# A change to a kernel

A Trainium2 kernel in raw Bass for eight cores. Each change is traced through the code before it is run; then its result is given, and at the end why.

## The inputs

From the reference program:

~~~python
D_MODEL = 2048
BATCH = 16
SEQ = 256
DEPTH = 1
DEC_BATCH = 8
DEC_SEQ = 1024
PAST_LEN = 512
GRID_W = 64
N_HEADS = 16
N_KV_HEADS = 4
HEAD_DIM = 128
ROPE_THETA = 10000.0
Q_BLOCK = 128
N_RET_HEADS = 8
RET_KEY_DIM = 128
RET_VAL_DIM = 256
RET_CHUNK = 128
D_FF = ((8 * D_MODEL // 3 + 255) // 256) * 256
EPS = 1e-6
ATTN_Q = N_HEADS * HEAD_DIM
ATTN_KV = N_KV_HEADS * HEAD_DIM
RET_QK = N_RET_HEADS * RET_KEY_DIM
RET_V = N_RET_HEADS * RET_VAL_DIM
IN_SPLITS = (ATTN_Q, ATTN_KV, ATTN_KV, RET_QK, RET_QK, RET_V, RET_V, D_MODEL, D_MODEL)
IN_OFFSETS = tuple(sum(IN_SPLITS[:i + 1]) for i in range(len(IN_SPLITS) - 1))
N_IN = sum(IN_SPLITS)
kernel_name = 'hybrid_gqa_retention_prefix_dit_step'
def setup_inputs(seed: int = 0) -> dict:
    key = jax.random.key(seed)
    ks = jax.random.split(key, 32)
    f32 = jnp.float32
    def nrm(k, shape, scale):
        return jax.random.normal(k, shape, f32) * scale
    base_decay = jnp.log(2.0 ** (5.0 + jnp.arange(N_RET_HEADS, dtype=f32)) - 1.0)
    return {
        'x_prompt': nrm(ks[0], (BATCH, SEQ, D_MODEL), 1.0),
        'x_sample': nrm(ks[1], (DEC_BATCH, DEC_SEQ, D_MODEL), 1.0),
        'cache_attn_k': nrm(ks[2], (DEC_BATCH, DEPTH, PAST_LEN, N_KV_HEADS, HEAD_DIM), 1.0),
        'cache_attn_v': nrm(ks[3], (DEC_BATCH, DEPTH, PAST_LEN, N_KV_HEADS, HEAD_DIM), 1.0),
        'state_ret_fwd': nrm(ks[4], (DEC_BATCH, DEPTH, N_RET_HEADS, RET_KEY_DIM, RET_VAL_DIM), 0.5),
        'state_ret_bwd': nrm(ks[5], (DEC_BATCH, DEPTH, N_RET_HEADS, RET_KEY_DIM, RET_VAL_DIM), 0.5),
        'c': nrm(ks[6], (DEC_BATCH, D_MODEL), 1.0),
        'c_ctx': nrm(ks[7], (D_MODEL,), 1.0),
        'norm_attn': 1.0 + nrm(ks[8], (DEPTH, D_MODEL), 0.01),
        'norm_ffn': 1.0 + nrm(ks[9], (DEPTH, D_MODEL), 0.01),
        'w_mod': nrm(ks[10], (DEPTH, D_MODEL, 6 * D_MODEL), 0.5 * D_MODEL ** -0.5),
        'b_mod': nrm(ks[11], (DEPTH, 6 * D_MODEL), 0.01),
        'w_in': nrm(ks[12], (DEPTH, D_MODEL, N_IN), D_MODEL ** -0.5),
        'q_norm': 1.0 + nrm(ks[13], (DEPTH, HEAD_DIM), 0.01),
        'k_norm': 1.0 + nrm(ks[14], (DEPTH, HEAD_DIM), 0.01),
        'ret_decay_fwd': base_decay[None, :] + nrm(ks[15], (DEPTH, N_RET_HEADS), 0.01),
        'ret_decay_bwd': base_decay[None, :] + nrm(ks[16], (DEPTH, N_RET_HEADS), 0.01),
        'ret_norm': 1.0 + nrm(ks[17], (DEPTH, RET_V), 0.01),
        'w_branch_attn': nrm(ks[18], (DEPTH, ATTN_Q, D_MODEL), ATTN_Q ** -0.5),
        'w_branch_ret': nrm(ks[19], (DEPTH, RET_V, D_MODEL), RET_V ** -0.5),
        'w_out': nrm(ks[20], (DEPTH, D_MODEL, D_MODEL), D_MODEL ** -0.5),
        'w_ffn_gate': nrm(ks[21], (DEPTH, D_MODEL, D_FF), D_MODEL ** -0.5),
        'w_ffn_up': nrm(ks[22], (DEPTH, D_MODEL, D_FF), D_MODEL ** -0.5),
        'w_ffn_down': nrm(ks[23], (DEPTH, D_FF, D_MODEL), D_FF ** -0.5),
        'final_norm': 1.0 + nrm(ks[24], (D_MODEL,), 0.01),
    }
~~~

## The kernel

This version passes the check below. Parts that the changes do not touch are left out, as marked.

~~~python
import itertools
import math
from contextlib import ExitStack
import numpy as np
import concourse.bass as bass
import concourse.mybir as mybir
from concourse.bass_utils import run_bass_kernel_spmd
F32 = mybir.dt.float32
BF16 = mybir.dt.bfloat16
I32 = mybir.dt.int32
AF = mybir.ActivationFunctionType
ALU = mybir.AluOpType
# ... lines 13 to 17 left out
NT = 12
# ... lines 19 to 26 left out
TILES = {
    "w_mod": [(0, 16, 256 * i, 256) for i in range(48)],
    "w_in": _w_in_tiles(),
# ... lines 30 to 36 left out
def win_idx(c0):
    if c0 < 3072:
        return 2 * (c0 // 512)
    return 12 + (c0 - 3072) // 256
def tile_offsets(name):
    offs, o = [], 0
    for (_, nk, _, nc_) in TILES[name]:
# ... lines 44 to 46 left out
def pack_weight(name, W):
    W = np.asarray(W, dtype=np.float32)
    if name == "w_in":
# ... lines 50 to 61 left out
class Plan:
    def __init__(self):
# ... lines 64 to 67 left out
        self.held = set()
        self.rot = 0
        self.nload = [0] * 11
# ... lines 71 to 74 left out
    def add(self, *item):
        self.items.append(item)
# ... lines 77 to 84 left out
    def pool(self, lst, v=1, a=0, hold=False):
        while lst[self.rot % len(lst)] in self.held:
            self.rot += 1
        i = lst[self.rot % len(lst)]
        self.rot += 1
        if hold:
            self.held.add(i)
        return self.bank(i, v, a)
    def load(self, name, idx, s=None):
# ... lines 94 to 96 left out
        ld = Load()
        self.nload[s] += 1
        ld.s, ld.val, ld.name, ld.idx, ld.after = s, 16 * self.nload[s], name, idx, self.slot_reader[s]
        ld.early = 0
        self.add("wload", ld)
        return ld
    def pair(self, name, i0, s0=None):
        return [self.load(name, i0 + i, None if s0 is None else s0 + i) for i in range(2)]
    def read(self, ld, u):
        self.slot_reader[ld.s] = u
    def read_early(self, ld):
        self.nearly += 1
        ld.early = self.nearly
        self.slot_reader[ld.s] = self.nearly
    def add_slot(self, s):
        self.wlist.insert(self.wrot, s)
def weave(main, main_total, fill, fill_total):
    want, got, alive = 0.0, 0.0, True
    for w in main:
        want += w / main_total * fill_total
        while alive and got < want:
            c = next(fill, None)
            if c is None:
                alive = False
            else:
                got += c
    if alive:
        for _ in fill:
            pass
ALLB = [0, 1, 2, 3, 4, 5, 6, 7]
NPT = 26
CHAIN_W = 7 * 1.4 + 4 * 0.8 + 3 * 0.8 + 6 * 3.5 + 3 * 1.0
def make_plan():
    P = Plan()
    modq = [c + 8 * i for c in range(8) for i in range(2)] + list(range(16, 48))
    P.mod = {}
    P.xtr = {}
    nstart = [0]
    def mod_step(u, s):
        cblk = modq.pop(0)
        ld = P.load("w_mod", cblk, s)
        P.add("mod", cblk, ld, u)
        P.read(ld, u)
        P.mod[cblk] = u
    def start_slot():
        n = nstart[0]
        nstart[0] += 1
        return (4, 5, 6, 0, 1)[n % 5] if n < 10 else (4, 5, 6)[n % 3]
    def x_trans(t):
        P.xtr[t] = (P.bank(6, 0, 1), P.bank(7, 1, 0))
        P.add("xtrans", t, *P.xtr[t])
    P.add("setup")
    for t in range(4):
        P.add("xload", t)
    P.add("xnorm", 0)
    for t in range(8):
        if t + 1 < 8:
            P.add("xnorm", t + 1)
        if t + 4 < 8:
            P.add("xload", t + 4)
        x_trans(t)
        mod_step(P.bank(t % 4), start_slot())
    kpair = P.pair("w_in", win_idx(2048), 7)
    P.add("tabs")
    KO = 6
    kuse = [None] * 8
    def mods_to(n):
        while 48 - len(modq) < n:
            mod_step(P.bank(6 + len(modq) % 2), start_slot())
    vpair = None
    mods_to(2)
    P.add("modulate", 0)
    for c in range(8):
        if c < 7:
            mods_to(2 * c + 4)
            P.add("modulate", c + 1)
        if c == 6:
            vpair = P.pair("w_in", win_idx(2560), 0)
            for t in range(8, 10):
                P.add("xload", t)
# ... lines 177 to 182 stand in the diff
            P.read(ld, kuse[t])
# ... lines 184 to 190 stand in the diff
            (P.kuse if role == "k" else P.quse[role])[t // 2] = u
            P.add("ztrans", i, t, u, role)
        for t in tiles:
            if t < pre:
                u = kuse[t]
            else:
                u = P.pool(banks, 1, 1, hold=True)
                for k0 in range(0, 16, step):
                    P.add("pmm", pair, t, u, k0, step)
                    if k0 + step < 16:
                        yield 0.216 * step
                    if k0 + 2 * step == 16 and scaled is not None and t % 2 == 1:
                        z_trans(scaled[0], scaled[1], P.pool(banks))
                        scaled = None
                        yield 0.45
                    if k0 + 2 * step == 16 and ready is not None and t % 2 == 0:
                        P.add("zrstd", ready[0] // 2)
                        rated = True
                P.held.discard(u.b)
                for ld in pair:
                    P.read(ld, u)
            if scaled is not None and t % 2 == 1:
                z_trans(scaled[0], scaled[1], P.pool(banks))
                scaled = None
            if ready is not None and t % 2 == 0:
                if not rated:
                    P.add("zrstd", ready[0] // 2)
                rated = False
                for a in range(2):
                    P.add("zscale", ready[0] + a, ready[1] + a, role)
                scaled, ready = ready, None
# ... lines 222 to 232 stand in the diff
        yield 1.0
        for a in range(2):
            P.add("zscale", ready[0] + a, ready[1] + a, role)
        yield 1.0
        z_trans(ready[0], ready[1], P.pool(banks))
        yield 0.45
    P.rot = 6
    kg = proj_gen(kpair, range(8), "k", ALLB, pre=KO, step=16)
    P.vuse = {}
    def v_tile(t):
        onact = t % 2 == 0 or t >= 8
        u = P.pool(ALLB, 1 if t >= 8 or not onact else 0, 1 if onact else 0)
        P.vuse[t] = u
# ... lines 246 to 256 stand in the diff
                P.add("xnorm", tt)
                P.add("xload", tt + 2)
        if t == 3:
            for tt in (8, 9):
                x_trans(tt)
            mod_step(P.pool(ALLB), 4)
        if t == 4:
            for tt in (10, 11):
                P.add("xnorm", tt)
        if t == 6:
            for tt in (10, 11):
# ... lines 268 to 294 stand in the diff
    P.osn = {}
    def attn_gen():
        units = []
        for g in range(4):
            for hl in range(4):
                for qi in range(2):
                    ents = [("S", g, hl, qi, kt) for kt in list(range(8)) + list(range(12, 16))]
                    if qi == 0:
                        ents += [("P", g, hl, 0, j) for j in range(2)]
                    units.append(ents)
        steps = [e for ents in units for e in ents]
        suse = {}
        pt_reader = {}
        pvq, delayed = [], []
        nmm = [0]
        def emit_score(ix):
            kind, g, hl, qi, kt = steps[ix]
            suse[ix] = P.bank(ix % 3, 0, 1)
            P.score_last[g] = suse[ix]
            P.add("score", kind, g, hl, qi, kt, suse[ix])
        def quad_items(g, hl, blk, kts, ixs):
            un = nun[0]
            nun[0] += 1
            uses = [P.bank(3), P.bank(4)]
            P.ounit[un] = uses
            for i in range(4):
                for e, ix in enumerate(ixs):
                    yield ("mm", (uses[i // 2], i, e, len(ixs), ix % NPT, kts(i)[e], g, suse[ix]))
                if i % 2 == 1:
                    yield ("nrm", (un, i // 2, uses[i // 2]))
            for ix in ixs:
                pt_reader[ix % NPT] = uses[1]
            yield ("out", (un, 4 * g + hl, blk, uses))
        def run_item(kind, x):
            if kind == "mm":
                P.add("pv", *x)
                nmm[0] -= 1
            elif kind == "nrm":
                P.add("nrm", *x)
            else:
                delayed.append([3, x])
        def pop(n):
            while pvq and n > 0:
                kind, x = pvq.pop(0)
                run_item(kind, x)
                n -= kind == "mm"
            while pvq and pvq[0][0] != "mm":
                run_item(*pvq.pop(0))
        def tick():
            for d_ in delayed:
                d_[0] -= 1
            while delayed and delayed[0][0] <= 0:
                un, head, blk, uses = delayed.pop(0)[1]
                u = P.pool([5, 6, 7])
                P.osn[un] = u
                P.add("oout", un, head, blk, uses, u)
        emit_score(0)
        emit_score(1)
        ix = 0
        for ents in units:
            ne = len(ents)
            for e in range(ne):
                if ix + 2 < len(steps):
                    emit_score(ix + 2)
                P.add("exp", ix % NPT, suse[ix], pt_reader.get(ix % NPT))
                pop(-(-nmm[0] // (ne - e)))
                tick()
                ix += 1
                yield 1.0
            ixs = list(range(ix - ne, ix))
            g, hl, qi = ents[0][1:4]
            kts = list(range(8)) + list(range(12, 16))
            new = list(quad_items(g, hl, qi, lambda i: kts, ixs[0:12]))
            if qi == 0:
                new += list(quad_items(g, hl, 2, lambda i: [8 + 2 * (i // 2) + j for j in range(2)], ixs[12:14]))
            pvq.extend(new)
            nmm[0] = sum(1 for k_, _ in pvq if k_ == "mm")
        while pvq:
            pop(6)
            tick()
            yield 0.5
        while delayed:
            tick()
            yield 0.5
    P.vr = {}
    def v_gen(h, s, banks, step):
        ld = P.load("w_in", win_idx(5120 + 256 * h), s)
        for t in range(NT):
            onact = t % 2 == 0
            u = P.pool(banks, int(not onact), int(onact), hold=True)
            for k0 in range(0, 16, step):
                P.add("rvmm", ld, t, u, k0, step)
                if k0 + step < 16:
                    yield 0.109 * step
            P.held.discard(u.b)
            P.read(ld, u)
            P.vr[h, t] = (u, onact)
            P.add("rvout", h, t, u, onact)
            yield 0.109 * step
    def v01():
        P.add("decay", nz[0])
        for h in range(2):
            for x in v_gen(h, 2 + h, [5, 6, 7], 8):
                yield x
            if len(modq):
                mod_step(P.pool([5, 6, 7]), 4)
# ... lines 401 to 416 stand in the diff
    P.add("ret0", P.ounit[P.nunits - 1][1])
    RB = [0, 1, 5]
    nu = [nun[0]]
    nbo = [0]
    P.kr, P.qr, P.kz, P.sg = {}, {}, {}, {}
    P.ns = [0]
    P.sfb, P.sbb = {}, {}
    P.scs, P.head, P.oq = {}, {}, {}
    P.ont_reader = {}
    def bo_bank():
        i = (2, 3, 6)[nbo[0] % 3]
        nbo[0] += 1
        return P.bank(i)
    def rproj_gen(h):
        ld = P.load("w_in", win_idx(3072 + 256 * h))
        for nb in range(3):
            u = P.pool(RB, 0, 1)
            P.kr[h, nb] = u
            P.add("rk", h, nb, ld, u)
            yield 3.46
            u = P.pool(RB, 1, 1)
            P.qr[h, nb] = u
            P.add("rq", h, nb, ld, u)
            P.read(ld, u)
            yield 3.46
        if h == 0:
            P.add("build_dc")
        if h >= 2:
            for x in v_gen(h, None, RB, 16):
                yield x
        for c6 in range(2):
            u = P.pool(RB, 1, 1)
            P.kz[h, c6] = u
            P.add("kz", h, c6, u)
            yield 0.4
        ld = P.load("w_in", win_idx(7168 + 256 * h))
        for e in range(2):
            for nb in range(3):
                u = P.pool(RB, 0, 1)
                P.sg[h, e, nb] = u
                P.add("rg", h, e, nb, ld, u)
                P.read(ld, u)
                yield 3.46
    def rproj_time(h):
        return 12 * 3.46 + 0.8 + (20.9 if h >= 2 else 0.0)
    held_last = []
    def chain_gen(h):
        def umm(c, c2):
            u = P.bank((4, 7)[nu[0] % 2])
            nu[0] += 1
            P.add("umm", h, c, c2, u)
            return u
        def state_copies(c, c2):
            P.ns[0] += 2
            P.sfb[h, c], P.sbb[h, c2] = P.ns[0] - 1, P.ns[0]
            return P.ns[0]
        n0 = state_copies(0, 7)
        P.add("state0", h, n0)
        uprev = None
        for i in range(7):
            u = umm(i, 7 - i)
            before = P.ns[0] if i == 0 else nlast
            nlast = state_copies(i + 1, 6 - i)
            P.add("lstep", h, i, u, uprev, before)
            uprev = u
            yield 1.4
            if i == 2 and held_last:
                held_last.pop()()
                yield 0.8
            if i in (1, 2, 3, 4):
                s, j = (i - 1) // 2, (i - 1) % 2
                c0 = 8 + 2 * s
                if j == 0:
                    u = umm(c0, c0 + 1)
                    nsp = state_copies(c0 + 1, c0)
                    P.add("pstep0", h, s, u, nsp)
                    pfirst = u
                else:
                    u = umm(c0 + 1, c0)
                    P.add("pstep1", h, s, u, nsp, pfirst)
# ... lines 497 to 533 left out
    for _ in rproj_gen(0):
        pass
# ... lines 536 to 545 left out
    P.mTn, P.tbx = {}, {}
    P.ba, P.br = {}, {}
    P.op_last = None
# ... lines 549 to 552 left out
    def gate(kind, b, cg):
        ld = P.load("w_in", win_idx((9216 if kind == "a" else 11264) + 256 * cg))
# ... lines 555 to 560 left out
    P.gate = {}
# ... lines 562 to 575 left out
    def C_gen(b, late):
# ... lines 577 to 581 left out
        for kind, cg in order:
            for _ in (gate(kind, b, cg) if kind in "ar" else branch(kind, b, cg, 1 if late and cg == 1 else 0)):
# ... lines 584 to 586 left out
    P.sqn = {}
    nsq = [0]
    def out_proj(b):
        for n in range(4):
            ws = P.pair("w_out", 2 * n)
# ... lines 592 to 600 left out
        P.sqn[b] = nsq[0]
    P.h2tr = {}
    P.h2_reader = {}
# ... lines 604 to 620 left out
    def firstc(n):
        for _ in range(n):
            next(c0)
# ... lines 624 to 628 left out
    for _ in range(2):
        next(c0)
# ... lines 631 to 635 left out
    for v_ in c0:
        pass
    P.w9 = P.nload[9]
    P.add_slot(9)
    for b in range(3):
        if b > 0:
            tl = tail_steps(b - 1)
            next(tl)
            for v_ in C_gen(b, False):
                if v_ is not None and v_[1] >= 1:
                    next(tl, None)
# ... lines 647 to 655 left out
    P.merge_tb = ntb[0]
    P.add("load_bcf", P.op_last)
    P.add("load_bcg", 1, 2, ntb[0])
    P.hid = {}
    P.ysq = {}
    def ffn_up(b, tl):
        for ti in range(22):
# ... lines 663 to 673 left out
            if tl is not None and ti >= 1:
                next(tl, None)
# ... lines 676 to 710 left out
    P.w10 = P.nload[10]
    P.add_slot(10)
    for b in range(3):
        tl = None
        if b == 0:
            tl = tail_steps(2)
            next(tl)
# ... lines 718 to 728 left out
class NS:
    pass
# ... lines 731 to 753 left out
def pe_program(nc, T, S, P):
# ... lines 755 to 766 left out
    def xtrans(t, ua, ub):
# ... lines 768 to 770 left out
        for k8, u in enumerate((ua, ub)):
# ... lines 772 to 786 left out
    def pmm(pair, t, u, k0, n):
        if k0 == 0:
            bank_free(u)
        for k in range(k0, k0 + n):
            slot_full(pair[k // 8])
            h_ready(pe, S, t, k)
            ins = mm(pbk[u.b][:], lhsT=hT[:, k, t * 128:(t + 1) * 128], rhs=wv(pair[k // 8], 8, 512)[:, k % 8, :], start=k == 0, stop=k == 15)
        if k0 + n == 16:
            ins.then_inc(S.full[u.b], 1)
    def ztrans(i, t, u, role):
# ... lines 797 to 803 left out
    def vtile(pair, t, u, onact):
        pmm(pair, t, u, 0, 16)
# ... lines 806 to 889 left out
    def umm(h, c, c2, u):
        bank_free(u)
        for j, cc in enumerate((c, c2)):
# ... lines 893 to 972 left out
    def h2trans(b, t, ua, ub):
        pe.wait_ge(S.xnn, 4 * b + t + 1)
        for k8, u in enumerate((ua, ub)):
# ... lines 976 to 1023 left out
def act_program(nc, T, S, P):
# ... lines 1025 to 1075 left out
    def zfront(i, t, u, role):
# ... lines 1077 to 1086 left out
    def vtile(pair, t, u, onact):
# ... lines 1088 to 1208 left out
def dve_program(nc, T, S, P):
    dve = Seq(nc.vector)
    pbk, hT = T.pbk, T.hT
    step = Count()
# ... lines 1213 to 1226 left out
    def rsqrt(v, n, last):
        x_, h_, y_, u_ = v[:, 0:n], v[:, n:2 * n], v[:, 2 * n:3 * n], v[:, 3 * n:4 * n]
        TS(u_.bitcast(I32), x_.bitcast(I32), 1, None, ALU.arith_shift_right).then_inc(S.vstep, 1)
        k = step.up()
        TS(h_, x_, -0.5, None, ALU.mult).then_inc(S.vstep, 1)
        kh = step.up()
        dve.wait_ge(S.vstep, k)
        TS(y_.bitcast(I32), u_.bitcast(I32), -1.0, 1597463007.0, ALU.mult, ALU.add).then_inc(S.vstep, 1)
        k = step.up()
        for r in range(3):
            dve.wait_ge(S.vstep, k)
            TT(u_, y_, y_, ALU.mult).then_inc(S.vstep, 1)
            dve.wait_ge(S.vstep, step.up())
            TT(u_, u_, h_, ALU.mult).then_inc(S.vstep, 1)
            dve.wait_ge(S.vstep, step.up())
            ins = STT(y_, u_, 1.5, y_, ALU.add, ALU.mult)
            if r < 2 or last is None:
                ins.then_inc(S.vstep, 1)
                k = step.up()
# ... lines 1246 to 1300 left out
    def zfront(i, t, u, role):
        tab, ni = (T.ktab, 1) if role == "k" else (T.qtab, 0)
# ... lines 1303 to 1312 left out
        if t < 8:
            TT(u3, z3, tab[:, 0, t, :].unsqueeze(1).to_broadcast([128, 4, 128]), ALU.mult).then_inc(S.vstep, 1)
            step.up()
# ... lines 1316 to 1321 left out
            step.up()
# ... lines 1323 to 1325 left out
            step.up()
# ... lines 1327 to 1330 left out
    def zscale(i, t, role):
# ... lines 1332 to 1340 left out
        if role == "k" and t >= 8:
            dve.wait_ge(S.zsc, i + 1)
            TT(u3, u3, rv, ALU.mult).then_inc(S.kraw, 1)
    def ztrans(i, t, u, role):
        bank_full(u)
        dst = T.kT if role == "k" else T.qT[role % 2]
        if role == 0:
# ... lines 1348 to 1350 left out
    def vtile(pair, t, u, onact):
# ... lines 1352 to 1361 left out
    def nrm(un, j, u):
# ... lines 1363 to 1368 left out
        dve.wait_ge(S.vstep, step.up())
# ... lines 1370 to 1431 left out
    def stats(h, cp, u):
# ... lines 1433 to 1436 left out
        k = [step.up(), step.up()]
        for e2 in range(2):
            dve.wait_ge(S.vstep, k[e2])
            nc.vector.bn_aggr(out=T.mv[:, i, e2, :], in_=T.stt[:, i, e2, :]).then_inc(S.vstep, 1)
            ka = step.up()
        dve.wait_ge(S.vstep, ka)
        TS(T.nw[:, i, 0:2].unsqueeze(2), T.mv[:, i, :, 1:2], EPS, None, ALU.add).then_inc(S.vstep, 1)
        kstat[i] = step.up()
# ... lines 1445 to 1512 left out
    def row_rstd(ts, nsq):
# ... lines 1514 to 1516 left out
        dve.wait_ge(S.vstep, step.up())
        TS(T.nw4[:, 0:n], T.nw4[:, 0:n], 1.0 / D, EPS, ALU.mult, ALU.add).then_inc(S.vstep, 1)
        dve.wait_ge(S.vstep, step.up())
# ... lines 1520 to 1553 left out
    def y_out(b, ts):
        row_rstd(ts, P.ysq[b, 3, ts[-1]])
        dve.wait_ge(S.bcf_in, 16)
        for i, t in enumerate(ts):
# ... lines 1558 to 1605 left out
def sp_program(nc, T, S, P):
# ... lines 1607 to 1624 left out
    def zscale(i, t, role):
        if role == "k" and t >= 8:
            sp.wait_ge(S.kraw, nk.up())
            dma(out=T.nk_d[(t - 8) * 128:(t - 7) * 128, :], in_=T.ut[i % 4][:]).then_inc(S.nk_out[i % 4], 16)
    def vtile(pair, t, u, onact):
# ... lines 1630 to 1637 left out
    def ret0(last):
# ... lines 1639 to 1641 left out
        for i, d in enumerate((T.sf_d, T.sb_d)):
            dma(out=T.S32[:, i, :], in_=d[0, :, :]).then_inc(S.st_in[i], 16)
    def states_out(h, n, u0, u1):
        sp.wait_ge(S.states, n)
        if h + 1 < 8:
            for i, d in enumerate((T.sf_d, T.sb_d)):
                dma(out=T.S32[:, i, :], in_=d[h + 1, :, :]).then_inc(S.st_in[i], 16)
        for s, u in enumerate((u0, u1)):
            sp.wait_ge(S.vdone[u.b], u.vdone)
            for i, d in enumerate((T.nsf_d, T.nsb_d)):
# ... lines 1652 to 1667 left out
    def load_or0():
        pass
# ... lines 1670 to 1731 left out
def build():
    nc = bass.Bass("TRN2", target_bir_lowering=False)
    T, S = NS(), NS()
    def din(name, shape):
        return nc.dram_tensor(name, list(shape), F32, kind="ExternalInput").ap()
    def dout(name, shape):
        return nc.dram_tensor(name, list(shape), F32, kind="ExternalOutput").ap()
# ... lines 1739 to 1754 left out
    def weight(nm, idx):
        (_, nk, _, nc_) = TILES[nm][idx]
# ... lines 1757 to 1778 left out
    def at(name, off, shape, dt):
        assert off % 32 == 0 and BASE + off + size(shape, dt) <= END, (name, off)
        cnt[0] += 1
        return nc.alloc_sbuf_tensor_at(f"sb_{name}_{cnt[0]}", list(shape), dt, offset=BASE + off)
# ... lines 1783 to 1815 left out
    T.wsl += [r(f"wsl{4 + i}", kb, [128, 4096], BF16) for i, kb in enumerate((112, 43, 54, 74, 82, 108, 68))]
# ... lines 1817 to 1839 left out
    T.vr = [r(f"vr{i}", 54 + 6 * i, [128, NT, 256], BF16) for i in range(2)]
# ... lines 1841 to 1843 left out
    T.kzf = r("kzf", 76, [128, NT, 128], BF16)
    T.kzb = r("kzb", 79, [128, NT, 128], BF16)
    T.Sfb = r("Sfb", 82, [128, NT, 256], BF16)
    T.Sbb = r("Sbb", 88, [128, NT, 256], BF16)
# ... lines 1848 to 1887 left out
        P = make_plan()
        P.x_reader = {t: P.xtr[t - 2][1] for t in (2, 3, 4, 5, 6, 7, 10, 11)}
        P.ta_reader = {}
# ... lines 1891 to 1898 left out
        P.junk_reader = {(b, i): P.h2tr[b - 1, 2 + i][1] for b in (1, 2) for i in range(2)}
# ... lines 1900 to 1935 left out
def kernel(x_prompt, x_sample, cache_attn_k, cache_attn_v, state_ret_fwd, state_ret_bwd, c, c_ctx,
           norm_attn, norm_ffn, w_mod, b_mod, w_in, q_norm, k_norm, ret_decay_fwd, ret_decay_bwd,
# ... lines 1938 to 1943 left out
    shared = {
        "ctab": ctab, "rtab": rtab, "rope": rope, "fnr": f(final_norm),
        "qkn": f(np.concatenate([np.asarray(q_norm[0], np.float32), np.asarray(k_norm[0], np.float32)])),
        "w_mod": pack_weight("w_mod", w_mod[0]), "w_in": pack_weight("w_in", w_in[0]),
# ... lines 1948 to 1973 left out
    res = run_bass_kernel_spmd(nc, in_maps, core_ids=list(range(8)))
# ... lines 1975 to 1991 left out
~~~

## The check

Each version is built for the chip and then run in the instruction-level simulator with its race detector on. The run must end, and the outputs must be finite and agree with the reference within bounds. A version can fail by a data race, a semaphore race, a deadlock, NaN or inf, wrong values, a read of memory that it has not written, or a refusal by the build. The simulator fills memory that was never written with NaN and refuses most reads of bytes that still belong to an earlier tile.

## Change 1, to the kernel above

~~~diff
--- before.py
+++ after.py
@@ -177,6 +177,7 @@
         for t in range(KO):
             if c == 0:
                 kuse[t] = P.bank(t, 1, 1)
+                P.held.add(t)
             P.add("pmm", kpair, t, kuse[t], 2 * c, 2)
     for t in range(KO):
         for ld in kpair:
@@ -184,7 +185,7 @@
     nz = [0]
     P.ztr = {}
     P.kuse, P.quse = {}, [{} for _ in range(4)]
-    def proj_gen(pair, tiles, role, banks, pre=0, mods=(), step=4):
+    def proj_gen(pair, tiles, role, banks, pre=0, mods=(), step=4, mslots=(4,)):
         ready, rated, scaled = None, False, None
         def z_trans(i, t, u):
             P.ztr[i // 2] = u
@@ -222,11 +223,13 @@
             i = nz[0]
             nz[0] += 1
             P.add("zfront", i, t, u, role)
+            if t < pre:
+                P.held.discard(u.b)
             if t % 2 == 1:
                 ready = (i - 1, t - 1)
             yield 0.216 * step
             if t in mods and len(modq):
-                mod_step(P.pool(banks), 4)
+                mod_step(P.pool(banks), mslots[mods.index(t) % len(mslots)])
                 yield 0.8
         yield 1.2
         P.add("zrstd", ready[0] // 2)
@@ -246,11 +249,8 @@
         P.add("vtile", vpair, t, u, onact)
         for ld in vpair:
             P.read(ld, u)
-    kdone = False
     for t in range(8):
-        for _ in range(3):
-            if not kdone and next(kg, "done") == "done":
-                kdone = True
+        next(kg)
         v_tile(t)
         if t == 1:
             for tt in (8, 9):
@@ -268,27 +268,40 @@
                 x_trans(tt)
             for k in range(16):
                 P.add("modulate_p", k)
-    for _ in kg:
-        pass
-    mod_step(P.pool(ALLB), 4)
-    P.q0first = P.nload[2]
     q0pair = P.pair("w_in", win_idx(0), 2)
     P.add("cache", P.slot_reader[5])
+    next(kg)
+    next(kg)
+    mod_step(P.pool(ALLB), 6)
     kg2 = proj_gen(kpair, range(8, 12), "k", ALLB, step=16)
+    qpairs = [None, None, None, None]
     for t in range(8, 12):
+        v_tile(t)
+        if t == 8:
+            next(kg)
+        if t == 9:
+            next(kg, None)
+            next(kg, None)
         next(kg2, None)
-        v_tile(t)
-    for _ in kg2:
-        pass
+    qpairs[1] = P.pair("w_in", win_idx(512), 0)
     mod_step(P.pool(ALLB), 4)
     P.ckuse = {}
-    q0 = proj_gen(q0pair, range(NT), 0, ALLB, mods=(1, 3, 5, 7, 9, 11), step=16)
-    for n_, _ in enumerate(q0):
+    q0banks = list(ALLB)
+    q0 = proj_gen(q0pair, range(NT), 0, q0banks, mods=(1, 3, 5, 7, 9, 11), step=16, mslots=(7, 8, 4))
+    next(kg2)
+    next(q0)
+    next(kg2)
+    next(q0)
+    next(kg2)
+    next(q0)
+    next(kg2)
+    for n_ in range(3, 18):
+        next(q0)
         if n_ in (8, 10, 12, 14):
             c = (n_ - 8) // 2
             P.ckuse[c] = P.pool(ALLB)
             P.add("cktrans", c, P.ckuse[c])
-    qpairs = [None, P.pair("w_in", win_idx(512), 0), None, None]
+    q0banks[:] = [5, 6, 7]
     nun = [0]
     P.score_last = {}
     P.ounit = {}
@@ -401,16 +414,22 @@
                 yield 0.8
     P.add("rtab")
     attn = attn_gen()
+    for _ in range(3):
+        for _ in range(2):
+            next(attn)
+        next(q0)
+    next(q0)
+    qpairs[2] = P.pair("w_in", win_idx(1024), 2)
     for g in range(4):
+        if g == 1:
+            qpairs[3] = P.pair("w_in", win_idx(1536), 0)
         if g < 3:
             fill = proj_gen(qpairs[g + 1], range(NT), g + 1, [5, 6, 7], mods=(0, 1, 3, 5, 6, 8, 10), step=4)
             ft = 12 * 3.46 + 6 * 0.45 + 7 * 0.8 + 3.2
-            n = 96 if g == 0 else 104
+            n = 90 if g == 0 else 104
             weave(itertools.islice(attn, n), n, fill, ft)
         else:
             weave(attn, 104 + 8, v01(), 2 * 20.9 + 1.6)
-        if g < 2:
-            qpairs[g + 2] = P.pair("w_in", win_idx(512 * (g + 2)), 2 - 2 * (g % 2))
     assert not modq
     P.nunits = nun[0]
     P.nzall = nz[0]
~~~

### Trace

1. The hunks, in order.
- `P.held.add(t)` for `kuse` banks 0 to 5. It is matched by `if t < pre: P.held.discard(u.b)` after `zfront`.
- `proj_gen` gains `mslots`, so the mod weights of q0 go to slots 7, 8 and 4.
- The V loop takes one `next(kg)` per tile instead of three.
- `P.q0first` is removed. `q0pair` (slots 2, 3) and `cache` are emitted earlier, and one mod moves to slot 6.
- `kg` drains inside the v tiles 8 and 9. `kg2` drains inside the start of q0.
- `qpairs[1]` (slots 0, 1) loads before q0. `q0banks` is cut to [5, 6, 7] afterwards, in place.
- Six attention steps run among q0's last items. `qpairs[2]` and `qpairs[3]` load at new points, and `n` is 90 for g = 0.

2. Generator lengths. With `step=16` a tile has no inner yield, because `k0 + step < 16` is false at k0 = 0, and neither `k0 + 2 * step == 16` branch fires. `kg` therefore yields 8 times for its tiles, then after 1.2, 1.0, 1.0 and 0.45, which is 12. The bare calls are 8 in the loop, 2 before the mod and 1 at t == 8, which makes 11. The two with a default make 13, which reaches the end. No StopIteration escapes, and all of `kg` is emitted.

3. `kg2` has 4 tiles and 4 tail yields, 8 in all. There are 4 calls in the loop and 4 bare calls around q0. The last yield follows its `z_trans`, so nothing is lost.

4. `q0` has 12 tiles, 6 mod yields and 4 tail yields, 22 in all. The calls are 3, then 15 for `range(3, 18)`, then 3 and 1, again 22. Call 18 ends the mod of tile 11; call 20 emits `zrstd`, call 21 `zscale`, call 22 the last `z_trans`. The indices 8, 10, 12 and 14 for `cktrans` are all inside the range, so `ckuse` 0 to 3 are set before attention.

5. Can a V tile get a bank whose K projection is not yet read? That would deadlock: PE would wait in `bank_free` while DVE or ACT waited for a full bank ahead of the `zfront`. By hand from rot = 6:
- t=0: zfront 0, V in bank 6. t=1: V in bank 7.
- t=2: held is {3, 4, 5}, V in bank 0. t=3: z_trans in 1, V in 2, mod in 3, after zfront 3 has released 3.
- t=4: V in bank 4, released just before. t=5: z_trans meets bank 5 held and skips to 6, zfront 5 releases 5, V in 7.
- t=6: K in 0, V in 1. t=7: K in 2, z_trans in 3, V in 4.
Each reuse follows the earlier use's consumer in plan order. `while lst[self.rot % len(lst)] in self.held` always finds a free bank, and held is empty after tile 5.

6. The old code's three calls per V tile let K run ahead. With one call, is K's last pair late for kg2? The `i` values are 0..7 from kg, 8..11 from kg2, then 12 on. zrstd 3 is emitted by the second call before the mod, zscale 6, 7 at t == 8 before kg2's zfront 8, and z_trans of pair 3 at t == 9 before zfront 9. `T.ut[i % 4]` for i = 10 needs tile 6 scaled, and zscale 6 has been emitted. This is the same distance as inside one generator.

7. The crossing from kg2 to q0 differs. Order: kg2 tail yield, zfront 12, zrstd 5, zfront 13, zscale 10 and 11, the mod, z_trans of pair 5, then tile 2 with zrstd 6, zscale 12 and 13, zfront 14. Within one generator, zfront 12 would follow zrstd 5 and zscale 10, 11. Does a buffer collide? `ut` is four deep: 10, 11, 12 and 13 are distinct, and pair 4 was scaled and its raw K store emitted at kg2's tile 10. zfront 14 reuses the buffer of 10 after pair 5 is scaled and its raw K store emitted. The squares' buffer is in left-out `zfront` and `zrstd` lines, so its depth cannot be read. zrstd numbers still rise 3, 4, 5, 6, and zscale still rises, so `dve.wait_ge(S.zsc, i + 1)` keeps its meaning. This stays a residual risk, with no printed line that fails.

8. Raw K output: `TT(u3, u3, rv, ALU.mult).then_inc(S.kraw, 1)` and `sp.wait_ge(S.kraw, nk.up())` run in zscale order 8, 9, 10, 11 on both queues. SP meets v tile 10 before zscale 8 and 9, which only delays it, since their producers precede in plan order. No cycle is seen.

9. Mod slots. Slot 7 (74 KB) and slot 8 (82 KB) held `kpair`. Its last reader is kg2's tile 11, recorded by `P.read(ld, u)`, and the first q0 mod load comes after it, so `ld.after` names that use. Slot 6 follows its own start-up mods. The printed later tenants of those bytes, for example `vr0` at 54 or `Sfb` at 82, are written far later. Buffers whose addresses are left out, if written behind a PE result issued after the mod, are ordered by PE completing matmuls in program order, as the Trainium skill's TensorE page states.

10. Mod count. 8 with the x tiles, to 16 in modulate, 1 at t == 3, then 2, 6 in q0, 7 in each of three fills, 2 in v01: 16 + 1 + 2 + 6 + 21 + 2 = 48. `assert not modq` holds. `mods.index(t) % 3` gives slots 7, 8, 4, 7, 8, 4.

11. Weight pairs. `qpairs[1]` in slots 0, 1 follows v tile 11, the last reader of `vpair`. `qpairs[2]` in slots 2, 3 follows q0's tile 11. `qpairs[3]` in slots 0, 1 is emitted after weave has drained the g = 0 fill. All get the right `slot_reader`. The first `q0pair` has no earlier reader of slots 2 and 3, so any guard for an older tenant is in left-out lines. It now also precedes a slot-4 load that used to delay it.

12. `P.q0first` is removed. No printed line reads it, and slot 2 is not loaded earlier, so it was 0. A use in the left-out DMA program would fail the build; that cannot be seen.

13. Attention overlap. Six attention calls emit scores 0 to 7, all "S" with qi = 0. The last q0 pair is prompt tiles 10 and 11, needed first by the "P" entries at ix = 12, 13. Banks: scores use 0 to 2 and the last z_trans uses 5 to 7. 6 + 90 = 96 steps, so the later 104, 104 and 112 still fit.

14. Weighing. Counts, banks, slots and orders close. The riskiest new access is zfront 12 ahead of zrstd 5 and zscale 10, 11, closed for `ut` by `T.ut[i % 4]` but not for the squares. Next come the early slot-2 load and the removed name. The forecast is a pass, with moderate confidence.

Verdict before the run: it passes the check (chance of passing: 64 in 100).

### Result

The version passed the check. It also gave the right result on a Trainium2 chip.

## Why change 1 passed

A near version deadlocked:

~~~text
DeadlockException: Deadlock detected!
simulate(): machine quiescent with 5 timeline(s) still parked — deadlock:
  Core 0: DVE waits for PE, PE waits for DVE.
  Core 0: DVE is stuck at I-25582 (EventSemaphore, just before kernel.py:1238): psum_full5 (Sem105) is 1 and must be >= 2. PE I-1181 (Matmult, kernel.py:818) would add 1, but comes 9 instructions after I-1172, where PE is stuck; 218 more instructions would add to it.
[cut]
~~~

From that version to this one:

~~~diff
--- before.py
+++ after.py
@@ -178,4 +178,5 @@
             if c == 0:
                 kuse[t] = P.bank(t, 1, 1)
+                P.held.add(t)
             P.add("pmm", kpair, t, kuse[t], 2 * c, 2)
     for t in range(KO):
@@ -223,4 +224,6 @@
             nz[0] += 1
             P.add("zfront", i, t, u, role)
+            if t < pre:
+                P.held.discard(u.b)
             if t % 2 == 1:
                 ready = (i - 1, t - 1)
~~~

The change thins K's lead over V to one `next(kg)` per tile, while `kuse` still occupies banks 0 to 5 from the earlier K matmuls. The easiest break is a rotation that hands out one of those banks before its `zfront` has read it. The rotation starts at `P.rot = 6`. Tile 5 of K emits `z_trans` before its own `zfront`. By then the pool has given 6, 7, 0, 1, 2, 3, 4, so 5 comes next. `P.held.add(t)` makes `while lst[self.rot % len(lst)] in self.held` skip to 6, and `P.held.discard(u.b)` frees 5 only after `P.add("zfront", i, t, u, role)`.

The near version lacks exactly these lines. There the transpose takes bank 5. PE stops in the bank's free wait, and DVE, in plan order, stops for the transposed result ahead of the `zfront` that would free the bank. The message agrees: `psum_full5` is 1, the fill for `kuse[5]`, and DVE needs 2. PE's adding matmul lies 9 instructions past where PE is stuck. The message does not name the transpose, but the line number does: up to there the near version is 16 lines longer than the first kernel, so its line 818 is line 802 there, among the left-out lines 797 to 803 of PE's `ztrans`.

The rule comes from the code: each engine follows plan order, so a bank's new use must be planned after the old use's reader if the engine that reads the old use would otherwise wait for the new use's result first.

The trace in hindsight. Step 5 decided it: "z_trans meets bank 5 held and skips to 6, zfront 5 releases 5" is the exact place where the near version stops. Recounting gives 12 yields for `kg`, 8 for `kg2`, 22 for `q0`, 48 mods and 96 attention steps up to the end of the g = 0 weave, as the trace has them. Steps 7, 11 and 12 leaned on left-out lines: the depth of the squares' buffer, any guard on slots 2 and 3, and readers of `P.q0first`. The pass settles these for the simulator, and the chip run also gave the right result.

To carry over. When a change spaces out the readers of PSUM banks filled early, walk the bank rotation by hand, transposes included, and check that no bank is planned for a new use before the instruction that reads its old one.
